# A change to a kernel

A Trainium2 kernel in Tile. Each change is traced through the code before it is run; then its result is given, and at the end why.

## The inputs

From the reference program:

~~~python
D_MODEL = 1024
BATCH = 1
SEQ = 256
DEPTH = 2
N_MIXERS = 2
CONV_WIDTH = 3
ATTN_GROUPS = ((128, 1), (512, 4), (2048, 16))
N_GROUPS = len(ATTN_GROUPS)
HEADS_PER_GROUP = 5
HEAD_DIM = 64
ATTN_WIDTH = N_GROUPS * HEADS_PER_GROUP * HEAD_DIM
ROPE_THETA = 10000.0
D_FF = 2816
N_EXPERTS = 8
TOP_K = 2
D_FF_EXPERT = 2816
RMS_EPS = 1e-6
N_EVEN = (DEPTH + 1) // 2
N_ODD = DEPTH // 2
kernel_name = "hybrid_conv_dilated_attn_moe_adaln"
_drawn_inputs = setup_inputs
def setup_inputs(seed: int = 0) -> dict:
    key = jax.random.key(seed)
    ks = jax.random.split(key, 20)
    D, F, FE, E = D_MODEL, D_FF, D_FF_EXPERT, N_EXPERTS
    def w(k, shape, fan_in, scale=1.0):
        return jax.random.normal(k, shape, jnp.float32) * (scale * fan_in ** -0.5)
    offsets = jax.random.randint(ks[2], (BATCH, 1), 0, 1024, dtype=jnp.int32)
    return {
        "x": jax.random.normal(ks[0], (BATCH, SEQ, D), jnp.float32),
        "c": jax.random.normal(ks[1], (BATCH, D), jnp.float32),
        "positions": offsets + jnp.arange(SEQ, dtype=jnp.int32)[None, :],
        "mod_w": w(ks[3], (DEPTH, 2, D, 3 * D), D, 0.5),
        "mod_b": 0.02 * jax.random.normal(ks[4], (DEPTH, 2, 3 * D), jnp.float32),
        "norm_g": 1.0 + 0.05 * jax.random.normal(ks[5], (DEPTH, 2, D), jnp.float32),
        "conv_w_in": w(ks[6], (N_EVEN, D, 3 * D), D),
        "conv_w": w(ks[7], (N_EVEN, CONV_WIDTH, D), CONV_WIDTH),
        "conv_w_out": w(ks[8], (N_EVEN, D, D), D),
        "ffn_w_gate": w(ks[9], (N_EVEN, D, F), D),
        "ffn_w_up": w(ks[10], (N_EVEN, D, F), D),
        "ffn_w_down": w(ks[11], (N_EVEN, F, D), F),
        "attn_w_qkv": w(ks[12], (N_ODD, D, 3 * ATTN_WIDTH), D),
        "attn_w_o": w(ks[13], (N_ODD, ATTN_WIDTH, D), ATTN_WIDTH),
        "router_w": w(ks[14], (N_ODD, D, E), D),
        "moe_w_gate": w(ks[15], (N_ODD, E, D, FE), D),
        "moe_w_up": w(ks[16], (N_ODD, E, D, FE), D),
        "moe_w_down": w(ks[17], (N_ODD, E, FE, D), FE),
        "final_g": 1.0 + 0.05 * jax.random.normal(ks[18], (D,), jnp.float32),
    }
def setup_inputs(seed=0):
    import zlib
    import numpy as np
    out = dict(_drawn_inputs(seed))
    spreads = {}
    factors = {}
    for name, (base, spread) in spreads.items():
        noise = np.random.default_rng([zlib.crc32(name.encode()), seed]).standard_normal(out[name].shape)
        drawn = base * np.exp(spread * noise) if base else spread * noise
        out[name] = __import__('jax').numpy.asarray(drawn.astype(out[name].dtype))
    for name, factor in factors.items():
        out[name] = (out[name] * factor).astype(out[name].dtype)
    return out
~~~

## The kernel

This version passes the check below. Parts that the changes do not touch are left out, as marked.

~~~python
from collections import deque
from contextlib import ExitStack
import numpy as np
import concourse.bass as bass
import concourse.tile as tile
from concourse import mybir
from concourse._compat import with_exitstack
F32 = mybir.dt.float32
F32R = mybir.dt.float32r
BF16 = mybir.dt.bfloat16
I32 = mybir.dt.int32
AF = mybir.ActivationFunctionType
OP = mybir.AluOpType
AX = mybir.AxisListType
P = 128
D = 1024
S = 256
NT = S // P
KT = D // P
FF = 2816
NE = 8
NH = 15
HPG = 5
HD = 64
AW = NH * HD
EPS = 1e-6
PIECES = [(c, min(512, FF - c)) for c in range(0, FF, 512)]
MAGIC = 12582912.0
NEG = -1.0e30
N_RAW = 5
N_SPLIT = 3
def turn_pieces():
    whole = int("28BE60DB9391054A7F09D5F47D4D377036D8A5664F10E4107F9458EAF7AEF158", 16)
    bits = [(whole >> (256 - 2 - 12 * (j + 1))) & 0xFFF for j in range(4)]
    return [float(np.float32(b * 2.0 ** (-2 - 12 * (j + 1)))) for j, b in enumerate(bits)]
@with_exitstack
def trunk_kernel(ctx: ExitStack, tc: tile.TileContext, a, out):
    nc = tc.nc
    ve, sc, pe, gp = nc.vector, nc.scalar, nc.tensor, nc.gpsimd
    cst = ctx.enter_context(tc.tile_pool(name="cst", bufs=1))
    pers = ctx.enter_context(tc.tile_pool(name="pers", bufs=1))
    ring = ctx.enter_context(tc.tile_pool(name="ring", bufs=N_SPLIT))
    psum = ctx.enter_context(tc.tile_pool(name="psum", bufs=1, space=bass.MemoryType.PSUM))
    ctx.enter_context(tc.manual_schedule())
    def f32(ap):
        return ap.bitcast(F32)
    def mm_tile():
        return psum.tile([P, 1024], F32, name="mm", tag="mm", bufs=3)
    def tp_tile():
        return psum.tile([P, 512], F32, name="tp", tag="tp", bufs=2)
    def mm(o, l, r, start, stop):
        pe.matmul(o, l, r, start=start, stop=stop, skip_group_check=True)
    cin = cst.tile([P, KT], F32, name="cin")
    nc.sync.dma_start(cin, a["c"].rearrange("b (p k) -> (b p) k", p=P))
    x = pers.tile([P, NT, D], F32, name="x")
    x_in = a["x"].rearrange("b (i p) d -> p (b i) d", p=P)
    cw_rows = cst.tile([24, P], F32, name="cw_rows")
    pos_i = cst.tile([P, NT], I32, name="pos_i")
    inv_f = cst.tile([P, 32], F32, name="inv_f")
    dif = cst.tile([P, P], F32, name="dif")
    gp.iota(dif, pattern=[[1, P]], base=0, channel_multiplier=-1, allow_small_or_imprecise_dtypes=True)
    ones = cst.tile([P, P], F32, name="ones")
    gp.memset(ones, 1.0)
    mhalf = cst.tile([P, P], F32, name="mhalf")
    gp.memset(mhalf, -0.5)
    eps = cst.tile([P, 1], F32, name="eps")
    gp.memset(eps, EPS)
    ident = cst.tile([P, P], F32, name="ident")
    ve.tensor_scalar(ident, dif, 0.0, None, op0=OP.is_equal)
    csil = cst.tile([P, KT], F32, name="csil")
    sc.activation(csil, cin, AF.Silu)
    warm = cst.tile([P, 1], F32, name="warm")
    sc.activation(warm, eps, AF.Sqrt)
    class Stream:
        def __init__(self):
            self.items = deque()
            self.ready = deque()
            self.held = 0
            self.slots = deque((ring, f"raw{n}", False) for n in range(N_RAW))
            self.late = deque()
        def add_slot(self, pool, tag, once=False):
            self.slots.append((pool, tag, once))
        def add_w(self, load, parts):
            self.items.append(("w", load, parts))
        def add_m(self, load, use):
            self.items.append(("m", load, use))
        def add_stop(self):
            self.items.append(("stop", None, None))
        def go(self):
            assert self.items[0][0] == "stop"
            self.items.popleft()
        def step(self, lo=True):
            kind, load, more = self.items.popleft()
            pool, tag, once = self.slots.popleft()
            if not once:
                self.slots.append((pool, tag, once))
            raw = pool.tile([P, 2048], F32, name="raw", tag=tag, bufs=1)
            load(raw)
            if kind == "m":
                more(raw)
                return
            hi = ring.tile([P, 2048], F32R, name="whi", tag="whi")
            lo_ = ring.tile([P, 2048], F32R, name="wlo", tag="wlo")
            self.ready.append((hi, lo_))
            for n, c0, c1 in more:
                sc.activation(hi[:n, c0:c1], raw[:n, c0:c1], AF.Copy)
            self.late.append((more, raw, hi, lo_))
            if lo:
                self.finish()
        def finish(self):
            while self.late:
                more, raw, hi, lo = self.late.popleft()
                for n, c0, c1 in more:
                    ve.tensor_sub(lo[:n, c0:c1], raw[:n, c0:c1], f32(hi[:n, c0:c1]))
        def room(self):
            return self.items and self.items[0][0] != "stop" and len(self.ready) + self.held < N_SPLIT
        def topup(self, most=99):
            n = len(self.ready)
            while self.room() and len(self.ready) - n < most:
                self.step()
        def get(self):
            while not self.ready:
                self.step()
            u = self.ready.popleft()
            self.held += 1
            self.topup()
            return u
        def done(self, most=99):
            self.held -= 1
            self.topup(most)
    st = Stream()
    def add_unit(w, k0, nk, c0, cw):
        def load(raw):
            nc.sync.dma_start(raw[:, :nk * cw].rearrange("p (k n) -> p k n", k=nk),
                              w[k0 * P:(k0 + nk) * P, c0:c0 + cw].rearrange("(k p) n -> p k n", p=P))
        st.add_w(load, [(P, 0, nk * cw)])
    class Mod:
        def __init__(self, n):
            self.l, self.j = divmod(n, 2)
            self.w = a["mod_w"][self.l, self.j].rearrange("(p k) n -> p k n", p=P)
            self.b = a["mod_b"][self.l, self.j]
        brow = None
        def start_ab(self):
            self.acc_ab = pers.tile([P, 2, 2, 512], F32, name="acc_ab")
            gp.memset(self.acc_ab, 0.0)
            for n in range(2):
                gp.dma_start(self.acc_ab[0:1, :, n], self.b[n * D:(n + 1) * D].rearrange("(o h n) -> o h n", o=1, h=2))
        def start_rows(self, dma=gp):
            self.A = pers.tile([P, D], F32, name="rowA")
            dma.dma_start(self.A[0:1], a["norm_g"][self.l, self.j].rearrange("(o n) -> o n", o=1))
            self.gb = pers.tile([P, D], F32, name="gb")
            gp.partition_broadcast(self.gb, self.A[0:1], channels=P)
            self.B = pers.tile([P, D], F32, name="rowB")
        def start_g(self):
            self.acc_g = pers.tile([P, D], F32, name="acc_g")
            gp.memset(self.acc_g, 0.0)
            gp.dma_start(self.acc_g[0:1], self.b[2 * D:3 * D].rearrange("(o n) -> o n", o=1))
        def add_ab(self, h, q):
            def load(raw):
                for s in range(2):
                    c0 = s * D + h * 512
                    nc.sync.dma_start(raw.rearrange("p (k s n) -> p k s n", k=2, s=2)[:, :, s, :],
                                      self.w[:, 2 * q:2 * q + 2, c0:c0 + 512])
            def use(raw):
                r = raw.rearrange("p (k s n) -> p k s n", k=2, s=2)
                for kk in range(2):
                    acc = self.acc_ab[:, h]
                    if self.brow is not None and q + kk == 0:
                        ve.tensor_scalar(acc, r[:, kk], csil[:, 0:1], None, op0=OP.mult)
                        continue
                    ve.scalar_tensor_tensor(acc, r[:, kk], csil[:, 2 * q + kk:2 * q + kk + 1], acc,
                                            op0=OP.mult, op1=OP.add)
            st.add_m(load, use)
        def add_g(self, q):
            def load(raw):
                nc.sync.dma_start(raw.rearrange("p (k n) -> p k n", k=2),
                                  self.w[:, 2 * q:2 * q + 2, 2 * D:3 * D])
            def use(raw):
                r = raw.rearrange("p (k n) -> p k n", k=2)
                for kk in range(2):
                    ve.scalar_tensor_tensor(self.acc_g, r[:, kk], csil[:, 2 * q + kk:2 * q + kk + 1], self.acc_g,
                                            op0=OP.mult, op1=OP.add)
            st.add_m(load, use)
        def rows_ab(self, h):
            c = slice(h * 512, h * 512 + 512)
            p1, p0 = tp_tile(), tp_tile()
            if self.brow is not None:
                mm(p1, mhalf[0:1], self.brow[:, 1, c], True, False)
                mm(p0, ones[0:1], self.brow[:, 0, c], True, False)
            mm(p1, mhalf, self.acc_ab[:, h, 1], self.brow is None, True)
            mm(p0, ones, self.acc_ab[:, h, 0], self.brow is None, True)
            sc.activation(self.B[:, c], p0, AF.Copy)
            ve.scalar_tensor_tensor(self.A[:, c], p1, -0.5, self.gb[:, c], op0=OP.add, op1=OP.mult)
        def rows_g(self, hs=(0, 1)):
            if hs[0] == 0:
                self.G = pers.tile([P, D], F32, name="rowG")
            for h in hs:
                c = slice(h * 512, h * 512 + 512)
                p0 = tp_tile()
                mm(p0, ones, self.acc_g[:, c], True, True)
                sc.activation(self.G[:, c], p0, AF.Copy)
    mods = [Mod(s) for s in range(4)]
    def plan(units, extra):
        n, m, k = len(units), len(extra), 0
        for i, u in enumerate(units):
            u()
            while k < m and k * n < (i + 1) * m:
                extra[k]()
                k += 1
    def unit(*args):
        return lambda: add_unit(*args)
    def mod_ab(n, hs):
        return [lambda h=h, q=q: mods[n].add_ab(h, q) for h in hs for q in range(4)]
    def mod_g(n):
        return [lambda q=q: mods[n].add_g(q) for q in range(4)]
    w_in, w_out = a["conv_w_in"][0], a["conv_w_out"][0]
    COLS = (D, 2 * D, 0)
# ... lines 218 to 229 left out
    def swiglu_units(wg, wu):
        us = []
        for c0, cw in PIECES:
            for w in (wg, wu):
                nk = 2048 // cw
                us += [unit(w, k0, nk, c0, cw) for k0 in range(0, KT, nk)]
        return us
    def down_units(wd):
        return [unit(wd, 2 * q, 2, 0, D) for q in range(FF // 256)]
# ... lines 239 to 246 left out
    QKV = [(AW, 512), (AW + 512, 448), (0, 512), (512, 448), (2 * AW, 512), (2 * AW + 512, 448)]
# ... lines 248 to 250 left out
    for q in range(3):
        add_unit(w_o, 2 * q, 2, 0, D)
    def load_last(raw):
        nc.sync.dma_start(raw[:, :D], w_o[6 * P:7 * P, :])
        nc.sync.dma_start(raw[:HD, D:], w_o[7 * P:AW, :])
    st.add_w(load_last, [(P, 0, D), (HD, D, 2 * D)])
    for e in range(NE):
        units = swiglu_units(a["moe_w_gate"][0, e], a["moe_w_up"][0, e])
        if e < NE - 1:
            units += down_units(a["moe_w_down"][0, e])
        else:
            units += [unit(a["moe_w_down"][0, e], k, min(4, FF // P - k), h * 512, 512)
                      for h in range(2) for k in range(0, FF // P, 4)]
        for u in units:
            u()
    ss = {}
    def square_sum(i, h):
        if h == 0:
            ss[i] = pers.tile([P, 2], F32, name="ss", bufs=4)
        scr = pers.tile([P, 512], F32, name="scr", tag="rtmp", bufs=3)
        sc.activation(scr, x[:, i, h * 512:h * 512 + 512], AF.Square, accum_out=ss[i][:, h:h + 1])
    def rstd_of(i):
        v = pers.tile([P, 1], F32, name="var", bufs=2)
        ve.tensor_scalar(v, ss[i][:, 0:1], ss[i][:, 1:2], 1.0 / D, op0=OP.add, op1=OP.mult)
        r = pers.tile([P, 1], F32, name="rms", bufs=2)
        sc.activation(r, v, AF.Sqrt, bias=eps)
        ve.tensor_scalar(v, v, EPS, None, op0=OP.add)
        ve.reciprocal(r, r)
        t = pers.tile([P, 1], F32, name="nwt", bufs=2)
        ve.scalar_tensor_tensor(t, r, v, r, op0=OP.mult, op1=OP.mult)
        y = pers.tile([P, 1], F32, name="rstd", bufs=4)
        ve.scalar_tensor_tensor(y, t, -3.0, r, op0=OP.add, op1=OP.mult)
        return y
    def modulated(i, rstd, mod, hs, h=None):
        if h is None:
            h = pers.tile([P, D], F32, name="h", tag="h", bufs=2)
        c = slice(hs[0] * 512, hs[-1] * 512 + 512)
        ve.scalar_tensor_tensor(h[:, c], x[:, i, c], rstd, mod.A[:, c], op0=OP.mult, op1=OP.mult)
        ve.tensor_add(h[:, c], h[:, c], mod.B[:, c])
        return h
    def split_to(hi, lo, src):
        sc.activation(hi, src, AF.Copy)
        ve.tensor_sub(lo, src, f32(hi))
    def transposed(h, i, q, hT):
        p = tp_tile().rearrange("p (k t) -> p k t", k=4)
        for k in range(4):
            pe.transpose(p[:, k], h[:, (4 * q + k) * P:(4 * q + k + 1) * P], ident)
        split_to(hT[0][:, 4 * q:4 * q + 4, i * P:(i + 1) * P], hT[1][:, 4 * q:4 * q + 4, i * P:(i + 1) * P], p)
    def new_hT():
        return (pers.tile([P, KT, S], F32R, name="hTh"), pers.tile([P, KT, S], F32R, name="hTl"))
    def residual(i, po, mod):
        for h in range(2):
            c = slice(h * 512, h * 512 + 512)
            tmp = pers.tile([P, 512], F32, name="rtmp", tag="rtmp", bufs=3)
            ve.tensor_mul(tmp, po[:, c], mod.G[:, c])
            ve.tensor_add(x[:, i, c], x[:, i, c], tmp)
            square_sum(i, h)
    def wide(po, u, xT, k0, nk, cw, first, last):
        hi, lo = (t[:, :nk * cw].rearrange("p (k n) -> p k n", k=nk) for t in u)
        for kk in range(nk):
            k = k0 + kk
            for f in range(cw // P):
                o = po[:, f * S:(f + 1) * S]
                fs = slice(f * P, (f + 1) * P)
                mm(o, hi[:, kk, fs], xT[0][:, k], first and kk == 0 and f % 2 == 0, False)
                mm(o, hi[:, kk, fs], xT[1][:, k], False, False)
                mm(o, lo[:, kk, fs], xT[0][:, k], False, last and kk == nk - 1)
    def rows(po, u, xs, first, last, cols):
        n = len(xs)
        for kk, (xh, xl) in enumerate(xs):
            r = xh.shape[0]
            for base, c0, cw in cols:
                wh, wl = (t[:r, kk * (2048 // 2 if base is None else base) + c0:][:, :cw] for t in u)
                o = po[c0] if isinstance(po, dict) else po[:, c0:c0 + cw]
                mm(o, xh, wh, first and kk == 0, False)
                mm(o, xh, wl, False, False)
                mm(o, xl, wh, False, last and kk == n - 1)
    HALVES = [(1024, 0, 512), (1024, 512, 512)]
    def out_proj(n_units, act, after, ahead, mid):
        po = [mm_tile() for _ in range(NT)]
        tail = min(N_SPLIT, n_units)
        for q in range(n_units - tail):
            u = st.get()
            for i in range(NT):
                rows(po[i], u, act(q, i), q == 0, False, HALVES)
            st.done()
        us = [st.get() for _ in range(tail)]
        for i in range(NT):
            for n, u in enumerate(us):
                q = n_units - tail + n
                rows(po[i], u, act(q, i), q == 0, q == n_units - 1, HALVES)
                if i == NT - 1:
                    st.done(ahead[n] if n < len(ahead) else 0)
                    if n == tail - 2:
                        mid()
            after(i, po[i])
    def transition(mod_prev, mod):
        nxt = {}
        def after(i, po):
            residual(i, po, mod_prev)
            nxt[i] = modulated(i, rstd_of(i), mod, (0, 1))
        return nxt, after
    cosw = cst.tile([P, NT, 64], F32, name="cosw")
    sinw = cst.tile([P, NT, 32], F32, name="sinw")
    order = (0, 2, 1)
    masks = [cst.tile([P, 3, (i + 1) * P], BF16, name=f"mk{i}") for i in range(NT)]
    def make_angles():
        def whole(o, i_):
            ve.tensor_scalar(o, i_, MAGIC, None, op0=OP.add)
            ve.tensor_scalar(o, o, -MAGIC, None, op0=OP.add)
        n = NT * 32
        tmp = pers.tile([P, 7, n], F32, name="angle_p", tag="rtmp", bufs=3)
        rnd = pers.tile([P, 7, n], F32, name="angle_r", tag="rtmp", bufs=3)
        ang, t1, t2 = (rnd[:, k] for k in range(3))
        two = pers.tile([P, 2, n], F32, name="angle_h", tag="rtmp", bufs=3)
        hi, lo = two[:, 0], two[:, 1]
        posf = cst.tile([P, NT], F32, name="posf")
# ... lines 368 to 370 left out
        ve.tensor_scalar(t1, ang, 4097.0, None, op0=OP.mult)
# ... lines 372 to 385 left out
        ve.tensor_scalar(quarter, turn, 0.25, None, op0=OP.add)
# ... lines 387 to 394 left out
    def make_masks():
        for i in range(NT):
            n = (i + 1) * P
            tmp = pers.tile([P, 2, n], I32, name="mdif", tag="rtmp", bufs=3)
            di, dm = tmp[:, 0], tmp[:, 1]
            gp.iota(di, pattern=[[-1, n]], base=i * P, channel_multiplier=1)
            tmp = pers.tile([P, 4, n], F32, name="mask", tag="h", bufs=2)
# ... lines 402 to 410 left out
    rw = cst.tile([P, KT, NE], F32, name="rw")
    tri = cst.tile([P, NE, NE], F32, name="tri")
    upper = cst.tile([P, P], BF16, name="upper")
    ones_b = cst.tile([P, P], BF16, name="ones_b")
    slot = cst.tile([P, P], F32, name="slot")
    def make_routing():
        nc.sync.dma_start(rw, a["router_w"][0].rearrange("(k p) e -> p k e", p=P))
        gp.iota(tri, pattern=[[1, NE], [-1, NE]], base=0, channel_multiplier=0, allow_small_or_imprecise_dtypes=True)
        ve.tensor_scalar(tri, tri, 0.0, None, op0=OP.is_gt)
        ve.tensor_scalar(upper, dif, 0.0, None, op0=OP.is_gt)
        ve.memset(ones_b, 1.0)
        gp.iota(slot, pattern=[[1, P]], base=1, channel_multiplier=0, allow_small_or_imprecise_dtypes=True)
    conv = ExitStack()
    pool = conv.enter_context(tc.tile_pool(name="conv", bufs=1))
    m0 = mods[0]
    m0.acc_ab = pers.tile([P, 2, 2, 512], F32, name="acc_ab")
    m0.brow = pool.tile([1, 2, D], F32, name="brow")
# ... lines 428 to 442 left out
    st.step(lo=False)
# ... lines 444 to 446 left out
    st.step(lo=False)
# ... lines 448 to 452 left out
    cwt = cst.tile([P, 24], F32, name="cwt")
# ... lines 454 to 456 left out
    zT = (pool.tile([P, KT, S], F32R, name="zh"), pool.tile([P, KT, S], F32R, name="zl"))
    def conv_uc(pc, cp, up):
        cs = pool.tile([P, 4, S], F32, name="cs", tag="cz")
        sc.activation(cs, cp.rearrange("p (f t) -> p f t", f=4), AF.Copy)
        v = pool.tile([P, 4, S + 2], F32, name="v")
        gp.memset(v[:, :, 0:2], 0.0)
        ve.tensor_mul(v[:, :, 2:], up.rearrange("p (f t) -> p f t", f=4), cs)
        taps = [pool.tile([P, 4, S], F32, name=f"tap{w}") for w in range(3)]
# ... lines 465 to 471 left out
    def conv_b(pc, bp, t):
        z = pool.tile([P, 4, S], F32, name="z", tag="cz")
        for f in (0, 2):
            fs = slice(f, f + 2)
            ve.tensor_mul(z[:, fs], bp.rearrange("p (f t) -> p f t", f=4)[:, fs], t[:, fs])
            ks = slice(pc * 4 + f, pc * 4 + f + 2)
            split_to(zT[0][:, ks], zT[1][:, ks], z[:, fs])
# ... lines 479 to 487 left out
    st.step(lo=False)
# ... lines 489 to 514 left out
    nxt, after = transition(m0, mods[1])
    mods[1].rows_ab(0)
    def after0(i, po):
        after(i, po)
        if i == 0:
            mods[2].start_ab()
    mods[1].rows_ab(1)
    hT = new_hT()
    def first_half():
        for q in range(2):
            transposed(nxt[0], 0, q, hT)
# ... lines 526 to 532 left out
    with tc.tile_pool(name="ffn", bufs=1) as pool:
        acts = (pool.tile([P, FF // P, S], F32R, name="ah"), pool.tile([P, FF // P, S], F32R, name="al"))
# ... lines 535 to 539 left out
        for n, (c0, cw) in enumerate(PIECES):
# ... lines 541 to 555 left out
            sg = pers.tile([P, 1024], F32, name="sgh", tag="h", bufs=2)
# ... lines 557 to 560 left out
        nxt, after = transition(mods[1], mods[2])
# ... lines 562 to 565 left out
    pool = attn.enter_context(tc.tile_pool(name="attn", bufs=1))
    if True:
        kT = pool.tile([P, 8, S], F32, name="kT")
        qT = pool.tile([P, 8, S], F32, name="qT")
        vv = pool.tile([P, NT, AW], F32, name="vv")
        oT = None
        pend = deque()
        def rope_post(po, i, cw, dst, b0):
            nh = cw // HD
            src = po[:, i * 512:i * 512 + cw].rearrange("p (h d) -> p h d", d=HD)
            r = pool.tile([P, 512], F32, name="rope", bufs=3)
            r2 = pool.tile([P, 512], F32, name="rope2")
# ... lines 578 to 585 left out
            def later():
                p = tp_tile()
                nb = (cw + P - 1) // P
                for b in range(nb):
                    w = min(P, cw - b * P)
                    pe.transpose(p[:w, b * P:(b + 1) * P], r[:, b * P:b * P + w], ident)
                full = cw // P
                sc.activation(dst[:, b0:b0 + full, i * P:(i + 1) * P],
                              p[:, :full * P].rearrange("p (b t) -> p b t", t=P), AF.Copy)
                if full < nb:
                    sc.activation(dst[:HD, b0 + full, i * P:(i + 1) * P], p[:HD, full * P:(full + 1) * P], AF.Copy)
            pend.append(later)
        for n, (c0, cw) in enumerate(QKV):
            if n == 2:
                mods[2].rows_g()
                mods[3].start_g()
                mods[3].start_rows()
            po = mm_tile()
            def part(i, kh, u):
                for kk in range(4):
                    k = 4 * kh + kk
                    ts = slice(i * P, (i + 1) * P)
                    wh, wl = (t[:, kk * cw:(kk + 1) * cw] for t in u)
                    o = po[:, i * 512:i * 512 + cw]
                    mm(o, hT[0][:, k, ts], wh, k == 0, False)
                    mm(o, hT[0][:, k, ts], wl, False, False)
                    mm(o, hT[1][:, k, ts], wh, False, k == KT - 1)
            def post(i):
                while pend:
                    pend.popleft()()
                if n < 4:
                    rope_post(po, i, cw, kT if n < 2 else qT, 4 * (n % 2))
                else:
                    sc.activation(vv[:, i, (n - 4) * 512:(n - 4) * 512 + cw], po[:, i * 512:i * 512 + cw], AF.Copy)
# ... lines 620 to 640 left out
        its = [(j, i) for j in range(HPG) for i in range(NT)]
        Ss, Ps, PTs = {}, {}, {}
        scale = HD ** -0.5
        def head(j, g):
            hd = order[g] * HPG + j
            return hd, slice(HD * (hd % 2), HD * (hd % 2) + HD)
        def scores(it):
# ... lines 648 to 653 left out
            s = pool.tile([P, 3, S], F32, name="s", bufs=3)
            mx = pool.tile([P, 1], F32, name="mx", bufs=3)
            den = pool.tile([P, 1], F32, name="den", bufs=3)
# ... lines 657 to 660 left out
        def expo(it):
            n = (it[1] + 1) * P
            s, mx, den = Ss[it]
            sc.activation(s[:, :, :n], s[:, :, :n], AF.Exp, bias=mx, scale=scale, accum_out=den)
        def norm(it):
            n = (it[1] + 1) * P
            s, mx, den = Ss[it]
            ve.reciprocal(den, den)
            ve.tensor_scalar(s[:, :, :n], s[:, :, :n], den, None, op0=OP.mult)
        def probs(it):
            s = Ss.pop(it)[0]
            n = it[1] + 1
            p = mm_tile()[:, :768].rearrange("p (g t) -> p g t", g=6)
            for g in range(3):
                for b in range(n):
                    pe.transpose(p[:, g * n + b], s[:, g, b * P:(b + 1) * P], ident)
            Ps[it] = p
        def probs_out(it):
            n = it[1] + 1
            pt = pers.tile([P, 6, P], F32, name="pt", tag="h", bufs=2)
            sc.activation(pt[:, :3 * n], Ps.pop(it)[:, :3 * n], AF.Copy)
            PTs[it] = pt
# ... lines 683 to 697 left out
        N = len(its)
# ... lines 699 to 710 left out
        def attn_act(q, i):
            r = []
            for k in (2 * q, 2 * q + 1):
                m = P if k < 7 else HD
                r.append((oT[0][:m, k, i * P:(i + 1) * P], oT[1][:m, k, i * P:(i + 1) * P]))
            return r
        attn.close()
        moe = ctx.enter_context(tc.tile_pool(name="moe", bufs=1))
        mods[3].rows_ab(0)
        mods[3].rows_ab(1)
        nxt, after = transition(mods[2], mods[3])
# ... lines 722 to 724 left out
        hT32 = moe.tile([P, KT, S], F32, name="hT32", tag="xgl")
    lg = moe.tile([P, NT, NE], F32, name="lg")
    sel = moe.tile([P, NT, NE], BF16, name="sel")
    gates = moe.tile([P, NT, NE], F32, name="gates")
    px = moe.tile([P, NT, NE], F32, name="px")
    def router(i):
        lp = tp_tile()
        for k in range(KT):
            mm(lp[:, :NE], hT32[:, k, i * P:(i + 1) * P], rw[:, k], k == 0, k == KT - 1)
        return lp
    def for_router(i):
        for q in range(2):
            p = tp_tile().rearrange("p (k t) -> p k t", k=4)
            for k in range(4):
                pe.transpose(p[:, k], nxt[i][:, (4 * q + k) * P:(4 * q + k + 1) * P], ident)
            sc.activation(hT32[:, 4 * q:4 * q + 4, i * P:(i + 1) * P], p, AF.Copy)
    def choose(i, lp):
        ve.tensor_copy(lg[:, i], lp[:, :NE])
        l = lg[:, i]
        gt = moe.tile([P, NE, NE], F32, name="rgt", bufs=2)
        eq = moe.tile([P, NE, NE], F32, name="req", bufs=2)
        other = l[:, None, :].to_broadcast([P, NE, NE])
        own = l[:, :, None].to_broadcast([P, NE, NE])
        ve.tensor_tensor(eq, other, own, op=OP.is_equal)
        ve.tensor_tensor(gt, other, own, op=OP.is_gt)
        ve.tensor_mul(eq, eq, tri)
        ve.tensor_add(gt, gt, eq)
        rank = moe.tile([P, NE], F32, name="rank", bufs=2)
        ve.tensor_reduce(rank, gt, axis=AX.X, op=OP.add)
# ... lines 754 to 759 left out
    def weigh(i):
        mx = moe.tile([P, 1], F32, name="rmx", bufs=2)
        ve.tensor_reduce(mx, lg[:, i], axis=AX.X, op=OP.max, negate=True)
        ex = moe.tile([P, NE], F32, name="rex", bufs=2)
        sc.activation(ex, lg[:, i], AF.Exp, bias=mx)
        den = moe.tile([P, 1], F32, name="rden", bufs=2)
        ve.scalar_tensor_tensor(gates[:, i], ex, 1.0, sel[:, i], op0=OP.mult, op1=OP.mult, accum_out=den)
        ve.reciprocal(den, den)
        ve.tensor_scalar(gates[:, i], gates[:, i], den, None, op0=OP.mult)
    xg, Gs, GTs = {}, {}, {}
    def one_hot(pr):
        G = pers.tile([P, NT, 2, P], F32R, name="G", tag="gb")
        for i in range(NT):
            for b in range(2):
                e = 2 * pr + b
                ve.tensor_scalar(G[:, i, b], slot, px[:, i, e:e + 1], None, op0=OP.is_equal)
        Gs[pr] = G
    def gather(pr, part):
        if part == 0:
            xg[pr] = (moe.tile([P, KT, S], F32R, name="xgh"), moe.tile([P, KT, S], F32R, name="xgl", tag="xgl"))
        which, q = divmod(part, 2)
        src = (hh, hl)[which]
        G = Gs[pr]
# ... lines 783 to 793 left out
    def gather_t(pr):
        G = Gs[pr]
        GT = moe.tile([P, 2, S], F32R, name="GT", bufs=2)
        p = tp_tile()
        for b in range(2):
            for i in range(NT):
                pe.transpose(p[:, b * S + i * P:b * S + (i + 1) * P], f32(G[:, i, b]), ident)
        sc.activation(GT.rearrange("p b t -> p (b t)"), p, AF.Copy)
        GTs[pr] = GT
    def finish_expert(e, po, hs=(0, 1), tiles=[]):
        if hs[0] == 0:
            tiles[:] = (pers.tile([P, D], F32R, name="oh", tag="acc_g"),
                        pers.tile([P, D], F32R, name="ol", tag="rowA"),
                        pers.tile([P, D], F32, name="og", tag="h", bufs=2))
        oh, ol, og = tiles
        for h in hs:
            c = slice(h * 512, h * 512 + 512)
            ve.tensor_mul(og[:, c], po[:, c], mods[3].G[:, c])
            split_to(oh[:, c], ol[:, c], og[:, c])
        def back(i, h):
            l = GTs[e // 2][:, e % 2, i * P:(i + 1) * P]
            p = tp_tile()
            c = slice(h * 512, h * 512 + 512)
            mm(p, l, oh[:, c], True, False)
            mm(p, l, ol[:, c], False, True)
            ve.scalar_tensor_tensor(x[:, i, c], p, gates[:, i, e:e + 1], x[:, i, c], op0=OP.mult, op1=OP.add)
        return [lambda i=i, h=h: back(i, h) for h in hs for i in range(NT)]
    def overflow():
        wg, wu, wd = a["moe_w_gate"][0], a["moe_w_up"][0], a["moe_w_down"][0]
        gov = moe.tile([P, NT, NE], F32, name="gov")
        for i in range(NT):
            ve.scalar_tensor_tensor(gov[:, i], px[:, i], P + 0.5, gates[:, i], op0=OP.is_gt, op1=OP.mult)
        for i in range(NT):
            hs = pers.tile([P, D], F32, name="ovs", tag="acc_g")
            ve.tensor_add(hs, f32(hh[:, i]), f32(hl[:, i]))
            hTo = pers.tile([P, KT, P], F32, name="ovt", tag="rowA")
            for q in range(2):
                p = tp_tile().rearrange("p (k t) -> p k t", k=4)
                for k in range(4):
                    pe.transpose(p[:, k], hs[:, (4 * q + k) * P:(4 * q + k + 1) * P], ident)
                sc.activation(hTo[:, 4 * q:4 * q + 4], p, AF.Copy)
            for e in range(NE):
                po = mm_tile()
                for f0 in range(0, FF, 256):
                    pg = mm_tile()
                    for n, w in enumerate((wg, wu)):
                        for k in range(0, KT, 2):
                            wt = pers.tile([P, 2, 256], F32, name="ovw", tag="rtmp", bufs=3)
                            nc.sync.dma_start(wt, w[e, k * P:(k + 2) * P, f0:f0 + 256].rearrange("(k p) n -> p k n", p=P))
                            for kk in range(2):
                                mm(pg[:, n * 512:n * 512 + 256], hTo[:, k + kk], wt[:, kk], k + kk == 0, k + kk == KT - 1)
                    sg = moe.tile([P, 256], F32, name="ova")
                    sc.activation(sg, pg[:, :256], AF.Silu)
                    ve.tensor_mul(sg, sg, pg[:, 512:768])
                    p = tp_tile()
                    for f in range(2):
                        pe.transpose(p[:, f * P:(f + 1) * P], sg[:, f * P:(f + 1) * P], ident)
                    sT = moe.tile([P, 2, P], F32, name="ovb")
                    sc.activation(sT.rearrange("p f t -> p (f t)"), p[:, :256], AF.Copy)
                    for f in range(2):
                        r0 = f0 + f * P
                        for h in range(2):
                            wt = pers.tile([P, 512], F32, name="ovd", tag="rtmp", bufs=3)
                            nc.sync.dma_start(wt, wd[e, r0:r0 + P, h * 512:h * 512 + 512])
                            mm(po[:, h * 512:h * 512 + 512], sT[:, f], wt, r0 == 0, r0 + P == FF)
                for h in range(2):
                    c = slice(h * 512, h * 512 + 512)
                    og = pers.tile([P, 512], F32, name="ovo", tag="rtmp", bufs=3)
                    ve.tensor_mul(og, po[:, c], mods[3].G[:, c])
                    ve.scalar_tensor_tensor(x[:, i, c], og, gov[:, i, e:e + 1], x[:, i, c], op0=OP.mult, op1=OP.add)
    out_proj(4, attn_act, after, (1, 1), lambda: for_router(0))
    hh = pers.tile([P, NT, D], F32R, name="hh", tag="hTh")
    hl = pers.tile([P, NT, D], F32R, name="hl", tag="hTl")
# ... lines 867 to 888 left out
    most = moe.tile([P, 1], F32, name="most")
    ve.tensor_reduce(most, cnt[:, :NE], axis=AX.X, op=OP.max)
    over = moe.tile([P, 1], I32, name="over")
    ve.tensor_scalar(over, most, P + 0.5, None, op0=OP.is_gt)
    fg = pers.tile([P, D], F32, name="fg", tag="rowB")
    gp.dma_start(fg[0:1], a["final_g"].rearrange("(o n) -> o n", o=1))
    gp.partition_broadcast(fg, fg[0:1], channels=P)
    sc.activation(fg, fg, AF.Copy, scale=-0.5)
    due = deque()
    used = 0
    def soon(n, fn):
        due.append((used + n, fn))
    def used_one():
        nonlocal used
        st.done()
        used += 1
        for _ in range(len(due)):
            when, fn = due.popleft()
            if when <= used:
                fn()
            else:
                due.append((when, fn))
    for e in range(NE):
# ... lines 912 to 915 left out
        for n, (c0, cw) in enumerate(PIECES):
            po = mm_tile()
            nk = 2048 // cw
            for w in range(2):
                for k0 in range(0, KT, nk):
                    u = st.get()
                    for kk in range(nk):
                        k = k0 + kk
                        wh, wl = (t[:, kk * cw:(kk + 1) * cw] for t in u)
                        o = po[:, w * 512:w * 512 + cw]
                        mm(o, xh[:, k, bs], wh, k == 0, False)
                        mm(o, xh[:, k, bs], wl, False, False)
                        mm(o, xl[:, k, bs], wh, False, k == KT - 1)
                    used_one()
            act = pers.tile([P, 512], F32, name="act", tag="h", bufs=2)
            sc.activation(act[:, :cw], po[:, :cw], AF.Silu)
            ve.tensor_mul(act[:, :cw], act[:, :cw], po[:, 512:512 + cw])
            def later(act=act, c0=c0, cw=cw, aT=aT):
                p = tp_tile()
                nf = cw // P
                for f in range(nf):
                    pe.transpose(p[:, f * P:(f + 1) * P], act[:, f * P:(f + 1) * P], ident)
                if not aT:
                    aT.extend(moe.tile([P, FF // P, P], F32R, name=n) for n in ("ah", "al"))
                fs = slice(c0 // P, c0 // P + nf)
                split_to(aT[0][:, fs].rearrange("p f t -> p (f t)"), aT[1][:, fs].rearrange("p f t -> p (f t)"),
                         p[:, :cw])
            soon(2, later)
            if e == NE - 1 and n == 2:
                flag = nc.values_load(over[0:1, 0:1], min_val=0, max_val=1)
                with tc.If(flag > 0):
                    overflow()
        if b == 1 and e < NE - 1:
            one_hot(pr + 1)
        po = mm_tile()
        def act_e(k):
            return aT[0][:, k], aT[1][:, k]
        if e == NE - 1:
            break
        for q in range(FF // 256):
            u = st.get()
            rows(po, u, [act_e(2 * q), act_e(2 * q + 1)], q == 0, q == FF // 256 - 1, HALVES)
            used_one()
# ... lines 959 to 965 left out
    for h in range(2):
        c = slice(h * 512, h * 512 + 512)
        for q in range(6):
            u = st.get()
            ks = range(4 * q, min(4 * q + 4, FF // P))
            for n, k in enumerate(ks):
                wh, wl = (t[:, n * 512:(n + 1) * 512] for t in u)
                ah, al = act_e(k)
                mm(po[:, c], ah, wh, k == 0, False)
                mm(po[:, c], ah, wl, False, False)
                mm(po[:, c], al, wh, False, k == FF // P - 1)
            used_one()
        fns = finish_expert(NE - 1, po, (h,))
        if h == 0:
            for i in range(NT):
                def end(i=i, fn=fns[i]):
                    fn()
                    square_sum(i, 0)
                    xf = moe.tile([P, 512], F32, name=f"xf{i}", tag="xgl" if i else "xgh")
                    ve.tensor_mul(xf, x[:, i, :512], fg[:, :512])
                    xs[i] = xf
                soon(2 + i, end)
            xs = {}
        else:
# ... lines 990 to 993 left out
            for i in range(NT):
                r = rstd_of(i)
                o = pers.tile([P, 512], F32, name="o", tag="rtmp", bufs=3)
# ... lines 997 to 1001 left out
_INS = ["x", "c", "positions", "mod_w", "mod_b", "norm_g", "conv_w_in", "conv_w", "conv_w_out", "ffn_w_gate",
        "ffn_w_up", "ffn_w_down", "attn_w_qkv", "attn_w_o", "router_w", "moe_w_gate", "moe_w_up", "moe_w_down",
        "final_g"]
def build(arrays):
    import concourse.bacc as bacc
    nc = bacc.Bacc("TRN2", target_bir_lowering=False, num_devices=1)
    args = {}
    for name, arr in arrays.items():
        args[name] = nc.dram_tensor(f"in_{name}_dram", arr.shape, mybir.dt.from_np(arr.dtype),
                                    kind="ExternalInput").ap()
    out = nc.dram_tensor("out_0_dram", (1, S, D), F32, kind="ExternalOutput").ap()
    with tile.TileContext(nc) as tc:
        trunk_kernel(tc, args, out)
    return nc
def kernel(**inputs):
    from concourse.bass_utils import run_bass_kernel_spmd
    arrays = {name: np.ascontiguousarray(inputs[name]) for name in _INS}
    freq = np.float32(10000.0) ** (-np.arange(0, HD, 2, dtype=np.float32) / np.float32(HD))
    arrays["inv_freq"] = np.ascontiguousarray(np.broadcast_to(freq.astype(np.float32), (P, HD // 2)))
    nc = build(arrays)
    r = run_bass_kernel_spmd(nc, [{f"in_{n}_dram": v for n, v in arrays.items()}], core_ids=[0])
    return r.results[0]["out_0_dram"]
~~~

## The check

Each version is built for the chip and then run in the instruction-level simulator with its race detector on. The run must end, and the outputs must be finite and agree with the reference within bounds. A version can fail by a data race, a semaphore race, a deadlock, NaN or inf, wrong values, a read of memory that it has not written, or a refusal by the build. The simulator fills memory that was never written with NaN and refuses most reads of bytes that still belong to an earlier tile. Tile gives a tile its slot at its first write; tiles of one tag take their slots in the order in which the code first writes them, while other ready work may be reordered; a deadlock over slots is found when the kernel is built.

## Change 1, to the kernel above

~~~diff
--- before.py
+++ after.py
@@ -39,7 +39,7 @@
     ve, sc, pe, gp = nc.vector, nc.scalar, nc.tensor, nc.gpsimd
     cst = ctx.enter_context(tc.tile_pool(name="cst", bufs=1))
     pers = ctx.enter_context(tc.tile_pool(name="pers", bufs=1))
-    ring = ctx.enter_context(tc.tile_pool(name="ring", bufs=N_SPLIT))
+    ring = ctx.enter_context(tc.tile_pool(name="ring", bufs=2 * N_SPLIT))
     psum = ctx.enter_context(tc.tile_pool(name="psum", bufs=1, space=bass.MemoryType.PSUM))
     ctx.enter_context(tc.manual_schedule())
     def f32(ap):
@@ -71,17 +71,25 @@
     sc.activation(csil, cin, AF.Silu)
     warm = cst.tile([P, 1], F32, name="warm")
     sc.activation(warm, eps, AF.Sqrt)
+    class Unit:
+        def __init__(self, half):
+            self.half = half
+            self.tiles = []
+        def at(self, c0, cw, n=P):
+            h, c0 = divmod(c0, self.half)
+            assert c0 + cw <= self.half
+            return tuple(t[:n, c0:c0 + cw] for t in self.tiles[h])
     class Stream:
         def __init__(self):
             self.items = deque()
             self.ready = deque()
-            self.held = 0
+            self.held = deque()
             self.slots = deque((ring, f"raw{n}", False) for n in range(N_RAW))
             self.late = deque()
         def add_slot(self, pool, tag, once=False):
             self.slots.append((pool, tag, once))
-        def add_w(self, load, parts):
-            self.items.append(("w", load, parts))
+        def add_w(self, load, half, parts):
+            self.items.append(("w", load, (half, parts)))
         def add_m(self, load, use):
             self.items.append(("m", load, use))
         def add_stop(self):
@@ -99,41 +107,49 @@
             if kind == "m":
                 more(raw)
                 return
-            hi = ring.tile([P, 2048], F32R, name="whi", tag="whi")
-            lo_ = ring.tile([P, 2048], F32R, name="wlo", tag="wlo")
-            self.ready.append((hi, lo_))
-            for n, c0, c1 in more:
-                sc.activation(hi[:n, c0:c1], raw[:n, c0:c1], AF.Copy)
-            self.late.append((more, raw, hi, lo_))
+            half, parts = more
+            u = Unit(half)
+            self.ready.append(u)
+            for n, c0, c1 in parts:
+                hi = ring.tile([P, 1024], F32R, name="whi", tag="whi")
+                lo_ = ring.tile([P, 1024], F32R, name="wlo", tag="wlo")
+                u.tiles.append((hi, lo_))
+                sc.activation(hi[:n, :c1 - c0], raw[:n, c0:c1], AF.Copy)
+                self.late.append((raw[:n, c0:c1], hi[:n, :c1 - c0], lo_[:n, :c1 - c0]))
             if lo:
                 self.finish()
         def finish(self):
             while self.late:
-                more, raw, hi, lo = self.late.popleft()
-                for n, c0, c1 in more:
-                    ve.tensor_sub(lo[:n, c0:c1], raw[:n, c0:c1], f32(hi[:n, c0:c1]))
+                raw, hi, lo = self.late.popleft()
+                ve.tensor_sub(lo, raw, f32(hi))
         def room(self):
-            return self.items and self.items[0][0] != "stop" and len(self.ready) + self.held < N_SPLIT
+            if not self.items or self.items[0][0] == "stop":
+                return False
+            kind, _, more = self.items[0]
+            n = len(more[1]) if kind == "w" else 2
+            return n + sum(len(u.tiles) for q in (self.ready, self.held) for u in q) <= 2 * N_SPLIT
         def topup(self, most=99):
             n = len(self.ready)
             while self.room() and len(self.ready) - n < most:
                 self.step()
-        def get(self):
+        def get(self, most=99):
             while not self.ready:
                 self.step()
             u = self.ready.popleft()
-            self.held += 1
-            self.topup()
+            self.held.append(u)
+            self.topup(most)
             return u
         def done(self, most=99):
-            self.held -= 1
+            self.held.popleft()
             self.topup(most)
     st = Stream()
     def add_unit(w, k0, nk, c0, cw):
         def load(raw):
             nc.sync.dma_start(raw[:, :nk * cw].rearrange("p (k n) -> p k n", k=nk),
                               w[k0 * P:(k0 + nk) * P, c0:c0 + cw].rearrange("(k p) n -> p k n", p=P))
-        st.add_w(load, [(P, 0, nk * cw)])
+        n = nk * cw
+        half = n // 2 if n > 1024 else n
+        st.add_w(load, half, [(P, c, c + half) for c in range(0, n, half)])
     class Mod:
         def __init__(self, n):
             self.l, self.j = divmod(n, 2)
@@ -253,7 +269,7 @@
     def load_last(raw):
         nc.sync.dma_start(raw[:, :D], w_o[6 * P:7 * P, :])
         nc.sync.dma_start(raw[:HD, D:], w_o[7 * P:AW, :])
-    st.add_w(load_last, [(P, 0, D), (HD, D, 2 * D)])
+    st.add_w(load_last, D, [(P, 0, D), (HD, D, 2 * D)])
     for e in range(NE):
         units = swiglu_units(a["moe_w_gate"][0, e], a["moe_w_up"][0, e])
         if e < NE - 1:
@@ -306,39 +322,37 @@
             ve.tensor_add(x[:, i, c], x[:, i, c], tmp)
             square_sum(i, h)
     def wide(po, u, xT, k0, nk, cw, first, last):
-        hi, lo = (t[:, :nk * cw].rearrange("p (k n) -> p k n", k=nk) for t in u)
         for kk in range(nk):
             k = k0 + kk
             for f in range(cw // P):
                 o = po[:, f * S:(f + 1) * S]
-                fs = slice(f * P, (f + 1) * P)
-                mm(o, hi[:, kk, fs], xT[0][:, k], first and kk == 0 and f % 2 == 0, False)
-                mm(o, hi[:, kk, fs], xT[1][:, k], False, False)
-                mm(o, lo[:, kk, fs], xT[0][:, k], False, last and kk == nk - 1)
-    def rows(po, u, xs, first, last, cols):
+                hi, lo = u.at(kk * cw + f * P, P)
+                mm(o, hi, xT[0][:, k], first and kk == 0 and f % 2 == 0, False)
+                mm(o, hi, xT[1][:, k], False, False)
+                mm(o, lo, xT[0][:, k], False, last and kk == nk - 1)
+    def rows(po, u, xs, first, last):
         n = len(xs)
         for kk, (xh, xl) in enumerate(xs):
             r = xh.shape[0]
-            for base, c0, cw in cols:
-                wh, wl = (t[:r, kk * (2048 // 2 if base is None else base) + c0:][:, :cw] for t in u)
-                o = po[c0] if isinstance(po, dict) else po[:, c0:c0 + cw]
+            for c0 in (0, 512):
+                wh, wl = u.at(kk * D + c0, 512, r)
+                o = po[:, c0:c0 + 512]
                 mm(o, xh, wh, first and kk == 0, False)
                 mm(o, xh, wl, False, False)
                 mm(o, xl, wh, False, last and kk == n - 1)
-    HALVES = [(1024, 0, 512), (1024, 512, 512)]
     def out_proj(n_units, act, after, ahead, mid):
         po = [mm_tile() for _ in range(NT)]
         tail = min(N_SPLIT, n_units)
         for q in range(n_units - tail):
             u = st.get()
             for i in range(NT):
-                rows(po[i], u, act(q, i), q == 0, False, HALVES)
+                rows(po[i], u, act(q, i), q == 0, False)
             st.done()
         us = [st.get() for _ in range(tail)]
         for i in range(NT):
             for n, u in enumerate(us):
                 q = n_units - tail + n
-                rows(po[i], u, act(q, i), q == 0, q == n_units - 1, HALVES)
+                rows(po[i], u, act(q, i), q == 0, q == n_units - 1)
                 if i == NT - 1:
                     st.done(ahead[n] if n < len(ahead) else 0)
                     if n == tail - 2:
@@ -605,7 +619,7 @@
                 for kk in range(4):
                     k = 4 * kh + kk
                     ts = slice(i * P, (i + 1) * P)
-                    wh, wl = (t[:, kk * cw:(kk + 1) * cw] for t in u)
+                    wh, wl = u.at(kk * cw, cw)
                     o = po[:, i * 512:i * 512 + cw]
                     mm(o, hT[0][:, k, ts], wh, k == 0, False)
                     mm(o, hT[0][:, k, ts], wl, False, False)
@@ -809,7 +823,10 @@
         for h in hs:
             c = slice(h * 512, h * 512 + 512)
             ve.tensor_mul(og[:, c], po[:, c], mods[3].G[:, c])
-            split_to(oh[:, c], ol[:, c], og[:, c])
+            sc.activation(oh[:, c], og[:, c], AF.Copy)
+        for h in hs:
+            c = slice(h * 512, h * 512 + 512)
+            ve.tensor_sub(ol[:, c], og[:, c], f32(oh[:, c]))
         def back(i, h):
             l = GTs[e // 2][:, e % 2, i * P:(i + 1) * P]
             p = tp_tile()
@@ -821,6 +838,7 @@
     def overflow():
         wg, wu, wd = a["moe_w_gate"][0], a["moe_w_up"][0], a["moe_w_down"][0]
         gov = moe.tile([P, NT, NE], F32, name="gov")
+        po, pg = mm_tile(), mm_tile()
         for i in range(NT):
             ve.scalar_tensor_tensor(gov[:, i], px[:, i], P + 0.5, gates[:, i], op0=OP.is_gt, op1=OP.mult)
         for i in range(NT):
@@ -833,9 +851,7 @@
                     pe.transpose(p[:, k], hs[:, (4 * q + k) * P:(4 * q + k + 1) * P], ident)
                 sc.activation(hTo[:, 4 * q:4 * q + 4], p, AF.Copy)
             for e in range(NE):
-                po = mm_tile()
                 for f0 in range(0, FF, 256):
-                    pg = mm_tile()
                     for n, w in enumerate((wg, wu)):
                         for k in range(0, KT, 2):
                             wt = pers.tile([P, 2, 256], F32, name="ovw", tag="rtmp", bufs=3)
@@ -918,14 +934,19 @@
             nk = 2048 // cw
             for w in range(2):
                 for k0 in range(0, KT, nk):
-                    u = st.get()
+                    quiet = e == NE - 1 and n == 3 and w == 0 and k0 == 0
+                    u = st.get(0 if quiet else 99)
                     for kk in range(nk):
                         k = k0 + kk
-                        wh, wl = (t[:, kk * cw:(kk + 1) * cw] for t in u)
+                        wh, wl = u.at(kk * cw, cw)
                         o = po[:, w * 512:w * 512 + cw]
                         mm(o, xh[:, k, bs], wh, k == 0, False)
                         mm(o, xh[:, k, bs], wl, False, False)
                         mm(o, xl[:, k, bs], wh, False, k == KT - 1)
+                    if quiet:
+                        flag = nc.values_load(over[0:1, 0:1], min_val=0, max_val=1)
+                        with tc.If(flag > 0):
+                            overflow()
                     used_one()
             act = pers.tile([P, 512], F32, name="act", tag="h", bufs=2)
             sc.activation(act[:, :cw], po[:, :cw], AF.Silu)
@@ -941,10 +962,6 @@
                 split_to(aT[0][:, fs].rearrange("p f t -> p (f t)"), aT[1][:, fs].rearrange("p f t -> p (f t)"),
                          p[:, :cw])
             soon(2, later)
-            if e == NE - 1 and n == 2:
-                flag = nc.values_load(over[0:1, 0:1], min_val=0, max_val=1)
-                with tc.If(flag > 0):
-                    overflow()
         if b == 1 and e < NE - 1:
             one_hot(pr + 1)
         po = mm_tile()
@@ -954,7 +971,7 @@
             break
         for q in range(FF // 256):
             u = st.get()
-            rows(po, u, [act_e(2 * q), act_e(2 * q + 1)], q == 0, q == FF // 256 - 1, HALVES)
+            rows(po, u, [act_e(2 * q), act_e(2 * q + 1)], q == 0, q == FF // 256 - 1)
             used_one()
             if b == 1:
                 if 2 <= q < 6:
@@ -969,7 +986,7 @@
             u = st.get()
             ks = range(4 * q, min(4 * q + 4, FF // P))
             for n, k in enumerate(ks):
-                wh, wl = (t[:, n * 512:(n + 1) * 512] for t in u)
+                wh, wl = u.at(n * 512, 512)
                 ah, al = act_e(k)
                 mm(po[:, c], ah, wh, k == 0, False)
                 mm(po[:, c], ah, wl, False, False)
@@ -977,6 +994,7 @@
             used_one()
         fns = finish_expert(NE - 1, po, (h,))
         if h == 0:
+            sc.activation(warm, eps, AF.Sqrt)
             for i in range(NT):
                 def end(i=i, fn=fns[i]):
                     fn()
~~~

### Trace

1. The hunks in order:
 - `ring` goes from `bufs=N_SPLIT` to `bufs=2 * N_SPLIT`, touching tags `whi` and `wlo`.
 - A class `Unit` is added. `held` becomes a deque and `add_w` takes `half`.
 - `step`, `finish`, `room`, `get` and `done` are rewritten: one hi and one lo tile of [P,1024] per part.
 - `add_unit` cuts a unit into parts, and `load_last` passes `D`.
 - `wide`, `rows`, `out_proj`, `part` and both expert loops read through `u.at`. `HALVES` is gone.
 - `finish_expert` issues both Copies before both subtractions.
 - `overflow` takes `po, pg` once, from tag `mm` (3 slots of 2 PSUM banks).
 - The `tc.If` moves from the end of n == 2 to the middle of n == 3 in the last expert, with `get(0)` before it.
 - A second `sc.activation(warm, eps, AF.Sqrt)` is added.

2. Space. `whi` took 3 × 2048 × 4 = 24576 bytes per partition and now takes 6 × 1024 × 4 = 24576. `wlo` is the same. The raw tiles name `bufs=1` themselves, so the pool default does not multiply them. There is no growth.

3. Unit shapes, checked against the assertion `c0 + cw <= self.half`.
 - cw = 512, nk = 4: n = 2048, half = 1024. The offsets 0, 512, 1024, 1536 map to (0,0), (0,512), (1,0), (1,512). All end at or below 1024.
 - cw = 256 (last piece, 2816 − 2560), nk = 8: offsets are multiples of 256, four per half.
 - QKV with cw = 448: `part` uses `for kk in range(4)`, so nk = 4, n = 1792, half = 896. The offsets 0, 448, 896, 1344 map to (0,0), (0,448), (1,0), (1,448), each ending at 448 or 896.
 - Down units, nk = 2, cw = 1024: `u.at(kk * D + c0, 512, r)` gives half kk, column 0 or 512.
 - Last expert's down, k = 20: nk = min(4, 2) = 2, n = 1024, and `n > 1024` is false, so half = 1024 with one part. `ks` is range(20, 22), so offsets 0 and 512 fit tile 0.
 - `wide` reads 128 columns at kk·cw + f·128. With half = 1024 and cw 512 or 256 no read straddles. The conv units' own arguments are left out.

4. Does any matmul read unwritten hi or lo bytes? Each part writes `hi[:n, :c1 - c0]`, and `late` carries matching views for lo. For `load_last` part 1 writes only 64 rows. `attn_act` gives `m = P if k < 7 else HD`, so for k = 7, r = 64 and `t[:n, ...]` takes those 64 rows. Part 0 is read with r = 128, written with n = 128. Read and written extents agree.

5. Slot accounting for `whi`. `room` asks n + tiles(ready) + tiles(held) ≤ 6. With every unit of two tiles this is 2 + 2c ≤ 6, so c ≤ 2, the same as the former `c < 3`. A "m" item counts n = 2, so the run-ahead of mod items is unchanged too. First trips: three units fill six slots and a fourth would not pass `room`. After `done` the count is 4, so a fourth two-tile unit would pass `room`. Its two hi writes take the slots of a unit whose matmuls are all issued already, so ACT waits on PE work that does not depend on it.

 Last trips: the one-tile unit may be admitted at a total of 5, giving 6. A following two-tile unit needs a total ≤ 4. The number of live tiles therefore never passes 6 by way of `room`.

 `get` steps without `room` only when `ready` is empty. In the tail of `out_proj`, before the third `get`, two units are held, which is four tiles, so one more gives six. `held.popleft()` drops the oldest unit, and `out_proj` finishes `us` in the order obtained. The expert loops hold one unit at a time.

6. Does the late lo ordering break with `step(lo=False)`? `finish` pops (raw, hi, lo) in creation order, hence lo tiles are first written in the same order as hi tiles. The raw tile is still read by those subtractions, so its reload waits for them. Operands are SBUF views at partition 0 with equal shapes; the Copy and the subtraction are the same instructions on narrower columns.

7. The `If` at its new place. At e = 7, n = 3, w = 0, k0 = 0 the matmuls of the first unit have written `po` of n = 3, whose groups are open until k = KT − 1. Inside, `po, pg = mm_tile(), mm_tile()` makes two more tiles of tag `mm`, first written pg, then po. Is a fourth slot needed? `po` of n = 2 was read by the Silu and by `ve.tensor_mul(act..., po[:, 512:512 + cw])`, both issued before n = 3 began, and those of n = 0 and n = 1 earlier still. Live tiles are n = 3's po, pg and overflow's po: three of three slots. In n = 4 the next po takes a slot whose last reader lies in the closed If.

 The old form, with a new `pg` for each f0, rotates slots while `po` lives; with n = 3's po also live it would have only one slot for pg. The new form reuses one tile instead, which needs no further slot.

8. Reuse of `pg` and `po` in overflow. Each f0 pass starts pg at k = 0 with start=True, and pg's previous Silu and multiply are ordered before it by Tile's dependency tracking. `pg` columns 0–255 lie in one bank and 512–767 in the next, so the two starts do not clear one another. `po` starts at `r0 == 0` for each e. The Trainium skill's PSUM page says `first_mm` clears bits only in the 2 KiB bank its output lies in. Overflow's banks differ from those of n = 3's po, so the open group keeps its partial sums if the branch runs.

9. Tags `acc_g`, `rowA` and `rtmp` in overflow. Do pending functions still need `oh` and `ol` of expert 6? The scheduling of those `back` functions is in lines left out (959–965). The branch now comes one unit later than before, so any function due earlier has had more chance to run, and none is added. The deferred `later` of n = 2 holds an `act` of tag `h`; overflow does not use `h`. It is due two units after n = 2 ends, so it runs after the If and reads its own act tile.

10. `quiet` control. `get(0)` makes `len(self.ready) - n < 0` false, so nothing is stepped beyond one unit if `ready` is empty. `used_one` after the If calls `done()`, which tops up again. `flag` reads `over`, written before the expert loop. Exactly one value of (e, n, w, k0) is quiet.

11. `finish_expert`. For hs = (0,1): mul and Copy on half 0, mul and Copy on half 1, then both subtractions of `ol` from `og` and `oh`. The data are the same and the `back` functions are returned afterwards. For (0,) and then (1,) the default list `tiles` still carries the three tiles over. Neighbouring ACT and VectorE instructions meet only through tracked tiles.

12. The added Sqrt writes `warm`, a constant-pool tile that no printed line reads, from `eps`, which was set at the start. It repeats an instruction already present, with the same engine and operands.

13. Weighing: the riskiest new access is the pair of `mm` tiles taken while n = 3's po is open. It closes with `po, pg = mm_tile(), mm_tile()` hoisted out of the loops, which keeps the count at exactly three. The half-tile indexing closes with the shapes of step 3. Remaining doubt lies in left-out conv lines and in expert 6's deferred functions. The forecast is that the version passes.

Verdict before the run: it passes the check (chance of passing: 88 in 100).

### Result

The version passed the check.

## Why change 1 passed

A near version deadlocked:

~~~text
DeadlockException: Deadlock detected!
Tile mm_10947 (needed by I-10927, BassTileConditionalBlock from kernel.py::949) is waiting for a slot of tag 'mm' (without tag= or offset=, a tile's tag is its name) of pool 'psum' (bufs=3); only 1 of that tag's slots is held (by mm_10900), but this control-flow block can't start until as many are free as its body uses.
If the tiles on a line above must be live at the same time, raise bufs= for their tag or give some of them another tag.
  line 1040, in kernel: nc = build(arrays)
  line 1032, in build: with tile.TileContext(nc) as tc:
~~~

From that version to this one:

~~~diff
--- before.py
+++ after.py
@@ -839,4 +839,5 @@
         wg, wu, wd = a["moe_w_gate"][0], a["moe_w_up"][0], a["moe_w_down"][0]
         gov = moe.tile([P, NT, NE], F32, name="gov")
+        po, pg = mm_tile(), mm_tile()
         for i in range(NT):
             ve.scalar_tensor_tensor(gov[:, i], px[:, i], P + 0.5, gates[:, i], op0=OP.is_gt, op1=OP.mult)
@@ -851,7 +852,5 @@
                 sc.activation(hTo[:, 4 * q:4 * q + 4], p, AF.Copy)
             for e in range(NE):
-                po = mm_tile()
                 for f0 in range(0, FF, 256):
-                    pg = mm_tile()
                     for n, w in enumerate((wg, wu)):
                         for k in range(0, KT, 2):
~~~

The place most likely to break is the moved branch. At e = 7, n = 3 it runs while `po` of n = 3 is still accumulating, because the groups only stop at `k == KT - 1`. That tile holds one of the three `mm` slots, so two are free when the conditional block must start.

The rule comes from the message: the block "can't start until as many are free as its body uses". In the near version the body called `po = mm_tile()` per expert and `pg = mm_tile()` per f0. The message shows one slot held by mm_10900, likely the `po` of n = 3, and the block refused with two free. That body's demand was therefore more than two. The printed version takes `po, pg = mm_tile(), mm_tile()` once, so the body uses two slots, and two are free.

In the earlier kernel the branch stood after `ve.tensor_mul(act[:, :cw], act[:, :cw], po[:, 512:512 + cw])` of n = 2. No `mm` tile was then still needed, so all three slots were available to the same in-loop calls.

Reusing one `pg` stays sound in the code: each pass starts at k + kk == 0. Execution of the overflow branch body is not shown by any printed result.

On a chip. No chip run of this version is shown, and a pass in the simulator leaves that open.

The trace in hindsight. The forecast was right, and step 7 decided it: one open `po` plus two hoisted tiles fill three slots. It lacked the block-start rule, which the message supplies.

Step 9 is false: "one unit later than before, so any function due earlier has had more chance to run". Due functions run only in `used_one`, which follows the `If`, so `used` is the same at both places.

Step 5 is false: "admitted at a total of 5, giving 6". The one-tile units are six apart among two-tile units, so the total is at most 4 at admission, giving 5; the bound of 6 still holds.

Steps 3 and 9 leaned on left-out lines (conv units, expert 6's functions); the pass settles these doubts for the simulator on the path it ran.

To carry over. When a conditional block moves to a point where a tile of a tag is still live, check that the slots left free cover all the slots that tag takes in the block's body, counting tiles allocated inside its loops.
